# SSD scan: how the within-chunk decay matrix is formed from the running sums, on ScalarE and VectorE

A Trainium2 kernel in raw Bass, reviewed for correctness before it was run.

## The reference

~~~python
import math
import jax, jax.numpy as jnp
from jax import lax
import numpy as np
D_MODEL = 1024
BATCH = 1
SEQ = 128
DEPTH = 2
DEC_BATCH = 1
DEC_SEQ = 1024
PAST_LEN = 128
GRID_W = 64
N_MIXERS = 2
N_HYENA = (DEPTH + 1) // 2
N_SSD = DEPTH // 2
RMS_EPS = 1e-6
HY_SHORT_W = 3
HY_EMB = 33
HY_BANDS = (HY_EMB - 1) // 2
HY_HIDDEN = 64
HY_SHORT_DECAY_FRAC = 0.3
HY_LONG_DECAY_FRAC = 1.5
HY_DECAY_TARGET = 1e-2
HY_MAX_DECAY = math.log(HY_DECAY_TARGET) / HY_SHORT_DECAY_FRAC
HY_MIN_DECAY = math.log(HY_DECAY_TARGET) / HY_LONG_DECAY_FRAC
SSD_D_INNER = 2 * D_MODEL
SSD_HEAD_DIM = 64
SSD_HEADS = SSD_D_INNER // SSD_HEAD_DIM
SSD_GROUPS = 4
SSD_STATE = 128
SSD_CONV_W = 5
SSD_CHUNK = 128
SSD_XBC = SSD_D_INNER + 2 * SSD_GROUPS * SSD_STATE
SSD_IN = SSD_D_INNER + SSD_XBC + 2 * SSD_HEADS
N_EXPERTS = 16
EXPERT_FF = 1024
EC_FACTOR = 2
kernel_name = 'hybrid_hyena_ssd_expert_choice_dit_step'
def _rmsnorm(x, g):
    x32 = x.astype(jnp.float32)
    y = x32 * lax.rsqrt(jnp.mean(x32 * x32, axis=-1, keepdims=True) + RMS_EPS)
    return y.astype(x.dtype) * g
def _adaln(cond, ada_w, ada_b):
    m = jax.nn.silu(cond) @ ada_w + ada_b
    return jnp.split(m[:, None, :], 6, axis=-1)
def _modulate(h, shift, scale):
    return h * (1 + scale) + shift
def _dwconv(x, w, b):
    k, ch = w.shape
    y = lax.conv_general_dilated(x, w[:, None, :].astype(x.dtype), window_strides=(1,),
                                 padding=[(k // 2, k // 2)],
                                 dimension_numbers=('NWC', 'WIO', 'NWC'),
                                 feature_group_count=ch)
    return y + b
def _sincos_2d(rows, cols, d):
    q = d // 4
    omega = 1.0 / (10000.0 ** (jnp.arange(q, dtype=jnp.float32) / q))
    t = jnp.arange(rows * cols)
    er = (t // cols).astype(jnp.float32)[:, None] * omega[None, :]
    ec = (t % cols).astype(jnp.float32)[:, None] * omega[None, :]
    return jnp.concatenate([jnp.sin(er), jnp.cos(er), jnp.sin(ec), jnp.cos(ec)], axis=-1)
def _hyena_filters(length, f_w1, f_b1, f_w2, f_b2, f_w3, f_freq):
    t = jnp.linspace(0.0, 1.0, length, dtype=jnp.float32)[:, None]
    w = 2.0 * math.pi * jnp.arange(length, dtype=jnp.float32)[:, None] / length
    f = jnp.linspace(1e-4, HY_BANDS - 1, HY_BANDS, dtype=jnp.float32)[None, :]
    z = jnp.concatenate([t, jnp.cos(f * w), -jnp.sin(f * w)], axis=-1)
    h = jnp.sin(f_freq * (z @ f_w1 + f_b1))
    h = jnp.sin(f_freq * (h @ f_w2 + f_b2))
    h = (h @ f_w3).astype(jnp.float32)
    deltas = jnp.linspace(HY_MIN_DECAY, HY_MAX_DECAY, D_MODEL, dtype=jnp.float32)
    window = jnp.exp(-t * jnp.abs(deltas)[None, :])
    return h[:, :D_MODEL] * window, h[:, D_MODEL:] * window
def _bidir_long_conv(u, h_fwd, h_bwd, bias):
    b, length, ch = u.shape
    n = 2 * length
    k = jnp.concatenate([h_fwd, jnp.zeros((1, ch), jnp.float32), h_bwd[1:][::-1]], axis=0)
    kf = jnp.fft.rfft(k, n=n, axis=0)
    u32 = u.astype(jnp.float32)
    uf = jnp.fft.rfft(u32, n=n, axis=1)
    y = jnp.fft.irfft(uf * kf[None], n=n, axis=1)[:, :length]
    return (y + u32 * bias.astype(jnp.float32)).astype(u.dtype)
def _hyena_mixer(h, in_w, in_b, short_w, short_b, f_w1, f_b1, f_w2, f_b2, f_w3, f_freq, f_bias, out_w):
    length = h.shape[1]
    u = _dwconv(h @ in_w + in_b, short_w, short_b)
    x0 = u[..., :D_MODEL]
    x1 = u[..., D_MODEL:2 * D_MODEL]
    v = u[..., 2 * D_MODEL:]
    h_fwd, h_bwd = _hyena_filters(length, f_w1, f_b1, f_w2, f_b2, f_w3, f_freq)
    v = _bidir_long_conv(v * x1, h_fwd, h_bwd, f_bias)
    return (v * x0) @ out_w
def _ssd_scan(x, dt, a, bm, cm, init):
    b, length = x.shape[:2]
    nc = length // SSD_CHUNK
    q, g, r = SSD_CHUNK, SSD_GROUPS, SSD_HEADS // SSD_GROUPS
    x = x.reshape(b, nc, q, g, r, SSD_HEAD_DIM)
    dt = dt.reshape(b, nc, q, g, r)
    bm = bm.reshape(b, nc, q, g, SSD_STATE)
    cm = cm.reshape(b, nc, q, g, SSD_STATE)
    a_cum = jnp.cumsum(dt * a.reshape(g, r), axis=2)
    xdt = x * dt[..., None]
    seg = a_cum[:, :, :, None] - a_cum[:, :, None, :]
    causal = jnp.tril(jnp.ones((q, q), dtype=bool))[None, None, :, :, None, None]
    decay = jnp.exp(jnp.where(causal, seg, -jnp.inf))
    cb = jnp.einsum('bclgn,bcsgn->bclsg', cm, bm)
    y_diag = jnp.einsum('bclsgr,bcsgrp->bclgrp', cb[..., None] * decay, xdt)
    decay_end = jnp.exp(a_cum[:, :, -1:] - a_cum)
    chunk_states = jnp.einsum('bcsgn,bcsgrp->bcgrpn', bm, xdt * decay_end[..., None])
    chunk_decay = jnp.exp(a_cum[:, :, -1])
    def step(s, inp):
        st, dec = inp
        return s * dec[..., None, None] + st, s
    init_g = init.astype(jnp.float32).reshape(b, g, r, SSD_HEAD_DIM, SSD_STATE)
    final, starts = lax.scan(step, init_g, (jnp.moveaxis(chunk_states, 1, 0), jnp.moveaxis(chunk_decay, 1, 0)))
    starts = jnp.moveaxis(starts, 0, 1)
    y_off = jnp.einsum('bclgn,bcgrpn->bclgrp', cm, starts) * jnp.exp(a_cum)[..., None]
    y = (y_diag + y_off).reshape(b, length, SSD_HEADS, SSD_HEAD_DIM)
    return y, final.reshape(b, SSD_HEADS, SSD_HEAD_DIM, SSD_STATE)
def _flip(t):
    return jnp.flip(t, axis=1)
def _ssd_mixer(h, init_f, init_b, in_w, conv_w, conv_b, dt_bias, a_log, d_skip, norm_g, out_w):
    b, length, _ = h.shape
    proj = h @ in_w
    z = proj[..., :SSD_D_INNER]
    xbc = jax.nn.silu(_dwconv(proj[..., SSD_D_INNER:SSD_D_INNER + SSD_XBC], conv_w, conv_b))
    dt_raw = proj[..., SSD_D_INNER + SSD_XBC:]
    gn = SSD_GROUPS * SSD_STATE
    xh = xbc[..., :SSD_D_INNER].reshape(b, length, SSD_HEADS, SSD_HEAD_DIM).astype(jnp.float32)
    bm = xbc[..., SSD_D_INNER:SSD_D_INNER + gn].reshape(b, length, SSD_GROUPS, SSD_STATE).astype(jnp.float32)
    cm = xbc[..., SSD_D_INNER + gn:].reshape(b, length, SSD_GROUPS, SSD_STATE).astype(jnp.float32)
    dt = jax.nn.softplus(dt_raw.astype(jnp.float32).reshape(b, length, 2, SSD_HEADS) + dt_bias.astype(jnp.float32))
    a = -jnp.exp(a_log.astype(jnp.float32))
    y_f, s_f = _ssd_scan(xh, dt[:, :, 0], a[0], bm, cm, init_f)
    y_b, s_b = _ssd_scan(_flip(xh), _flip(dt[:, :, 1]), a[1], _flip(bm), _flip(cm), init_b)
    y = y_f + _flip(y_b) + d_skip.astype(jnp.float32)[:, None] * xh
    y = y.reshape(b, length, SSD_D_INNER) * jax.nn.silu(z.astype(jnp.float32))
    y = _rmsnorm(y, norm_g).astype(h.dtype)
    return y @ out_w, s_f, s_b
def _expert_choice_ffn(h, w_router, w_gate, w_up, w_down):
    b, length, _ = h.shape
    cap = EC_FACTOR * length // N_EXPERTS
    aff = jax.nn.softmax((h @ w_router).astype(jnp.float32), axis=-1)
    gate, idx = lax.top_k(jnp.swapaxes(aff, 1, 2), cap)
    bi = jnp.arange(b)[:, None, None]
    xe = h[bi, idx]
    hid = jax.nn.silu(jnp.einsum('becd,edf->becf', xe, w_gate)) * jnp.einsum('becd,edf->becf', xe, w_up)
    ye = jnp.einsum('becf,efd->becd', hid, w_down)
    return jnp.zeros_like(h).at[bi, idx].add((gate[..., None] * ye).astype(h.dtype))
def setup_inputs(seed: int = 0) -> dict:
    key = jax.random.key(seed)
    ks = iter(jax.random.split(key, 48))
    def nrm(shape, scale):
        return jax.random.normal(next(ks), shape, jnp.float32) * scale
    dt0 = jnp.exp(jax.random.uniform(next(ks), (N_SSD, 2, SSD_HEADS), jnp.float32,
                                     math.log(1e-3), math.log(1e-1)))
    return {
        'x_prompt': nrm((BATCH, SEQ, D_MODEL), 1.0),
        'x_sample': nrm((DEC_BATCH, DEC_SEQ, D_MODEL), 1.0),
        'state_ssd': nrm((DEC_BATCH, N_SSD, 2, SSD_HEADS, SSD_HEAD_DIM, SSD_STATE), 0.1),
        'c': nrm((DEC_BATCH, D_MODEL), 1.0),
        'c_ctx': nrm((D_MODEL,), 1.0),
        'norm_g': 1.0 + nrm((DEPTH, 2, D_MODEL), 0.05),
        'ada_w': nrm((DEPTH, D_MODEL, 6 * D_MODEL), 0.5 * D_MODEL ** -0.5),
        'ada_b': nrm((DEPTH, 6 * D_MODEL), 0.01),
        'hy_in_w': nrm((N_HYENA, D_MODEL, 3 * D_MODEL), D_MODEL ** -0.5),
        'hy_in_b': nrm((N_HYENA, 3 * D_MODEL), 0.01),
        'hy_short_w': nrm((N_HYENA, HY_SHORT_W, 3 * D_MODEL), HY_SHORT_W ** -0.5),
        'hy_short_b': nrm((N_HYENA, 3 * D_MODEL), 0.01),
        'hy_f_w1': nrm((N_HYENA, HY_EMB, HY_HIDDEN), HY_EMB ** -0.5),
        'hy_f_b1': nrm((N_HYENA, HY_HIDDEN), 0.1),
        'hy_f_w2': nrm((N_HYENA, HY_HIDDEN, HY_HIDDEN), HY_HIDDEN ** -0.5),
        'hy_f_b2': nrm((N_HYENA, HY_HIDDEN), 0.1),
        'hy_f_w3': nrm((N_HYENA, HY_HIDDEN, 2 * D_MODEL), 0.1 * HY_HIDDEN ** -0.5),
        'hy_f_freq': 1.0 + nrm((N_HYENA, HY_HIDDEN), 0.05),
        'hy_f_bias': nrm((N_HYENA, D_MODEL), 1.0),
        'hy_out_w': nrm((N_HYENA, D_MODEL, D_MODEL), D_MODEL ** -0.5),
        'ssd_in_w': nrm((N_SSD, D_MODEL, SSD_IN), D_MODEL ** -0.5),
        'ssd_conv_w': nrm((N_SSD, SSD_CONV_W, SSD_XBC), SSD_CONV_W ** -0.5),
        'ssd_conv_b': nrm((N_SSD, SSD_XBC), 0.01),
        'ssd_dt_bias': dt0 + jnp.log(-jnp.expm1(-dt0)),
        'ssd_A_log': jnp.log(jax.random.uniform(next(ks), (N_SSD, 2, SSD_HEADS), jnp.float32, 1.0, 16.0)),
        'ssd_D': 1.0 + nrm((N_SSD, SSD_HEADS), 0.05),
        'ssd_norm_g': 1.0 + nrm((N_SSD, SSD_D_INNER), 0.05),
        'ssd_out_w': nrm((N_SSD, SSD_D_INNER, D_MODEL), SSD_D_INNER ** -0.5),
        'moe_router': nrm((DEPTH, D_MODEL, N_EXPERTS), D_MODEL ** -0.5),
        'moe_w_gate': nrm((DEPTH, N_EXPERTS, D_MODEL, EXPERT_FF), D_MODEL ** -0.5),
        'moe_w_up': nrm((DEPTH, N_EXPERTS, D_MODEL, EXPERT_FF), D_MODEL ** -0.5),
        'moe_w_down': nrm((DEPTH, N_EXPERTS, EXPERT_FF, D_MODEL), EXPERT_FF ** -0.5),
        'final_norm_g': 1.0 + nrm((D_MODEL,), 0.05),
    }
def reference(x_prompt, x_sample, state_ssd, c, c_ctx, norm_g, ada_w, ada_b,
              hy_in_w, hy_in_b, hy_short_w, hy_short_b, hy_f_w1, hy_f_b1, hy_f_w2, hy_f_b2,
              hy_f_w3, hy_f_freq, hy_f_bias, hy_out_w,
              ssd_in_w, ssd_conv_w, ssd_conv_b, ssd_dt_bias, ssd_A_log, ssd_D, ssd_norm_g, ssd_out_w,
              moe_router, moe_w_gate, moe_w_up, moe_w_down, final_norm_g):
    rows = x_sample.shape[1] // GRID_W
    xp = x_prompt
    xs = x_sample + _sincos_2d(rows, GRID_W, D_MODEL).astype(x_sample.dtype)[None]
    new_ssd = []
    for i in range(DEPTH):
        sh1p, sc1p, g1p, sh2p, sc2p, g2p = _adaln(c_ctx[None, :], ada_w[i], ada_b[i])
        sh1s, sc1s, g1s, sh2s, sc2s, g2s = _adaln(c, ada_w[i], ada_b[i])
        hp = _modulate(_rmsnorm(xp, norm_g[i, 0]), sh1p, sc1p)
        hs = _modulate(_rmsnorm(xs, norm_g[i, 0]), sh1s, sc1s)
        j = i // N_MIXERS
        if i % N_MIXERS == 0:
            hy = (hy_in_w[j], hy_in_b[j], hy_short_w[j], hy_short_b[j], hy_f_w1[j], hy_f_b1[j],
                  hy_f_w2[j], hy_f_b2[j], hy_f_w3[j], hy_f_freq[j], hy_f_bias[j], hy_out_w[j])
            mp = _hyena_mixer(hp, *hy)
            ms = _hyena_mixer(hs, *hy)
        else:
            sp = (ssd_in_w[j], ssd_conv_w[j], ssd_conv_b[j], ssd_dt_bias[j], ssd_A_log[j],
                  ssd_D[j], ssd_norm_g[j], ssd_out_w[j])
            zeros = jnp.zeros((xp.shape[0], SSD_HEADS, SSD_HEAD_DIM, SSD_STATE), jnp.float32)
            mp, s_f, s_b = _ssd_mixer(hp, zeros, zeros, *sp)
            new_ssd.append(jnp.stack([s_f, s_b], axis=1))
            ms, _, _ = _ssd_mixer(hs, state_ssd[:, j, 0], state_ssd[:, j, 1], *sp)
        xp = xp + g1p * mp
        xs = xs + g1s * ms
        moe = (moe_router[i], moe_w_gate[i], moe_w_up[i], moe_w_down[i])
        xp = xp + g2p * _expert_choice_ffn(_modulate(_rmsnorm(xp, norm_g[i, 1]), sh2p, sc2p), *moe)
        xs = xs + g2s * _expert_choice_ffn(_modulate(_rmsnorm(xs, norm_g[i, 1]), sh2s, sc2s), *moe)
    y_prompt = _rmsnorm(xp, final_norm_g)
    y_sample = _rmsnorm(xs, final_norm_g)
    new_state_ssd = jnp.stack(new_ssd, axis=1)
    return (y_prompt, y_sample, new_state_ssd)
_drawn_inputs = setup_inputs
def setup_inputs(seed=0):
    import zlib
    import numpy as np
    out = dict(_drawn_inputs(seed))
    spreads = {}
    factors = {'state_ssd': 3.582,
     'hy_in_b': 4.124,
     'hy_short_b': 4.477,
     'hy_f_freq': 3.306,
     'ssd_conv_b': 3.818,
     'ssd_D': 8.0,
     'ssd_norm_g': 3.925}
    for name, (base, spread) in spreads.items():
        noise = np.random.default_rng([zlib.crc32(name.encode()), seed]).standard_normal(out[name].shape)
        drawn = base * np.exp(spread * noise) if base else spread * noise
        out[name] = __import__('jax').numpy.asarray(drawn.astype(out[name].dtype))
    for name, factor in factors.items():
        out[name] = (out[name] * factor).astype(out[name].dtype)
    return out
~~~

## The kernel before

This version produced NaN or inf:

~~~text
NonfiniteError: dt.float32@scan_cum_set+1152:[[6144, 128], [1, 128]]_acted has 3426 nonfinite elements, 20.91064453125%
~~~

Parts that the change does not touch are left out, as marked.

~~~python
from contextlib import ExitStack
import numpy as np
import concourse.bass as bass
from concourse import mybir
F32 = mybir.dt.float32
F32R = mybir.dt.float32r
U32 = mybir.dt.uint32
ALU = mybir.AluOpType
ACT = mybir.ActivationFunctionType
AX = mybir.AxisListType
P = 128
D = 1024
KD = D // P
TILES = 9
CTX_ROWS = 128
LAT = 1024
TOK = CTX_ROWS + LAT
CTX, LATENT = 0, 1
EPS = 1e-6
HALF = 512
HY_HID = 64
HY_EMB = 33
NFFT = 2 * LAT
HEADS = 32
HEAD = 64
INNER = 2 * D
GROUPS = 4
XBC_TILES = 24
Z_TILES = 16
EXPERTS = 16
CAP_LAT = 2 * LAT // EXPERTS
CAP_CTX = 2 * CTX_ROWS // EXPERTS
SLOTS = CAP_LAT + CAP_CTX
GAPPED = TOK + 2
LAT_AT = CTX_ROWS + 2
THIRD = TOK // 3
# ... lines 37 to 55 left out
class Mem:
# ... lines 57 to 62 left out
    def sb(self, name, shape, dt=F32):
        return self.ctx.enter_context(self.nc.sbuf_tensor(self.prefix + name, shape, dt))
    def psum(self, name="banks"):
        return self.ctx.enter_context(self.nc.psum_tensor(self.prefix + name, [P, 8, HALF], F32))
    def sem(self, name):
        sem = self.nc.alloc_semaphore(name=self.prefix + name)
        self.sems.append(sem)
        return sem
ADA_SLOTS = 4
ADA_K = KD // ADA_SLOTS
FRONT_PIECES = 4
F_ROW = 16
COND_PAD = 32
# ... lines 76 to 108 left out
def phase_front(nc, io, keep):
    mod = keep["modulation"]
    rows = mod.rows
    with ExitStack() as ctx:
        m = Mem(nc, ctx, "front_")
        RING = 3
# ... lines 115 to 119 left out
        HF = 3
# ... lines 121 to 155 left out
        PIECE_BANK = (3, 4, 3, 4)
        WEIGHTS_BEHIND = (2, 3)
        ACT_K = 5
        FIRST, SECOND = range(0, KD // 2), range(KD // 2, KD)
        THIRDS_BEHIND = {5: ((0, 0, FIRST),), 6: ((0, 0, SECOND),), 7: ((1, 0, FIRST),),
                         8: ((1, 0, SECOND), (0, 1, range(KD)), (1, 1, range(KD)))}
        PARAM_BANK, MOD_BANK = 7, 4
# ... lines 163 to 170 left out
        with nc.Block() as block:
# ... lines 172 to 202 left out
            def _(act):
# ... lines 204 to 216 left out
                def tile_evict(t):
# ... lines 218 to 222 left out
                    for k in range(0, ACT_K):
                        gain, shift = args(t, k)
                        act.activation(hf[:, t % HF, k, :], turned_x(k),
                                       ACT.Identity, bias=shift, scale=gain).then_inc(s_ea, 1)
                def tile_lead(t):
                    if t == 0:
# ... lines 229 to 295 left out
            def _(dve):
# ... lines 297 to 349 left out
                for t in range(TILES + 3):
# ... lines 351 to 363 left out
                    if t == 0:
                        filt.first_angle(dve, pb, 1)
def modulation_columns(dve, keep, layer, c, ks, shift, scale, s_gain):
    if shift is not None:
        dve.tensor_copy(keep["shift1"][:, layer, c, ks].rearrange("p (n j) -> p n j", j=4), shift).then_inc(s_gain, 1)
# ... lines 369 to 372 left out
def phase_norm(nc, io, keep, layer):
    x_rows = io["x_dram"].rearrange("(t p) d -> t p d", p=P)
    with ExitStack() as ctx:
        m = Mem(nc, ctx, f"norm{layer}_")
        RING = 4
# ... lines 378 to 380 left out
        HF = 3
# ... lines 382 to 384 left out
        LOADS_BEHIND, DT_SPLIT_AT, SPLIT_AT = RING - 1, 3, 4
        FIRST, SECOND = range(0, KD // 2), range(KD // 2, KD)
        THIRDS_BEHIND = {5: ((None, 0, FIRST),), 6: ((None, 0, SECOND),), 7: ((0, 0, FIRST),),
# ... lines 388 to 405 left out
        with nc.Block() as block:
# ... lines 407 to 416 left out
            def _(act):
# ... lines 418 to 428 left out
                def tile_evict(t):
# ... lines 430 to 432 left out
                    for k in range(0, 4):
                        gain, shift = args(t, k)
                        act.activation(hf[:, t % HF, k, :], pb[:, 6 + k // 4, (k % 4) * P:(k % 4 + 1) * P],
                                       ACT.Identity, bias=shift, scale=gain).then_inc(s_ea, 1)
                def tile_lead(t):
                    act.wait_ge(s_ea, 4 * t + 4)
# ... lines 439 to 517 left out
HY_PARTS = (1, 2, 0)
HY_TILES = 24
# ... lines 520 to 522 left out
def phase_hyena_in(nc, io, keep):
    mod = keep["modulation"]
    rows = mod.rows
    with ExitStack() as ctx:
# ... lines 527 to 556 left out
        LAST_BLOCK = HY_TILES // 3 - 1
        LAST = 2 * 12 - FRONT_PIECES
# ... lines 559 to 572 left out
        with nc.Block() as block:
# ... lines 574 to 604 left out
            def _(pe):
                def project(q):
                    pe.wait_ge(s_lo, q + 1)
                    if q >= 2:
                        pe.wait_ge(s_ev, q - 1)
                        pe.wait_ge(s_row, min(q - 1, LAST))
                    product3(pe, lambda piece: pb[:, bank(q) + piece, 0:THIRD],
                             (split[:, q % 2, 0, :, :], split[:, q % 2, 1, :, :]), lambda w_, k: w_[:, k, :],
# ... lines 613 to 639 left out
            def _(act):
                def evict(q):
# ... lines 642 to 653 left out
                    act.activation(pad[:, pd, THIRD + 3:GAPPED + 1].rearrange("p (a c) -> p a c", c=THIRD),
                                   pb[:, bank(q) + 1:bank(q) + 3, 0:THIRD], ACT.Identity, bias=bias).then_inc(s_ev, 1)
                    act.wait_ge(s_ev, q + 1)
                    act.activation(mid[:, pd, :], pad[:, pd, 1:1 + GAPPED], ACT.Identity,
                                   bias=prm[:, 2, 96 + part * 8 + blk:97 + part * 8 + blk],
                                   scale=prm[:, 2, 24 + part * 8 + blk:25 + part * 8 + blk]).then_inc(s_mid, 1)
                def lead(q):
                    act.wait_ge(keep["s_hy_w"][q % 3], 16 * (q // 3 + 1))
# ... lines 662 to 751 left out
TAPS = 2 * LAT + 2 * CTX_ROWS
TAP_TILES = TAPS // P
FOLD = TAPS // 2
ROUND = 1.5 * 2.0 ** 23
TWO_PI_HI = 6.28125
TWO_PI_LO = float(2 * np.pi - 6.28125)
PI_IN = 3.1415925
class Filter:
    PIECES = 3
    WIDTH = FOLD // PIECES
    def __init__(self, nc, m, io, filt, prm, columns, later, mod):
        self.io, self.filt, self.col = io, filt, columns
        self.bias, self.freq = [prm[:, 3, F_ROW + n:F_ROW + n + 1] for n in range(2)], prm[:, 3, F_ROW + 2:F_ROW + 3]
        with ExitStack() as until_lead:
            self.z, arg, turns = [until_lead.enter_context(nc.sbuf_tensor("filter_" + name, shape, F32)) for name, shape in
                                  (("clock", [HY_EMB, TAPS]), ("angle", [P, FOLD]), ("turns", [P, FOLD]))]
            mod.ahead = until_lead.enter_context(nc.sbuf_tensor("pieces_ahead", [P, FRONT_PIECES - 1, ADA_SLOTS, ADA_K, HALF], F32))
# ... lines 769 to 806 left out
    def first_angle(self, dve, pb, layer):
# ... lines 808 to 815 left out
        dve.tensor_scalar(arg[:, :].rearrange("p (a c) -> p a c", c=self.WIDTH), pb[:, 0:self.PIECES, 0:self.WIDTH],
                          self.freq, col[:, layer:1 + layer], ALU.mult, ALU.add).then_inc(self.s_first, 1)
    def other_angles(self, dve, layer):
        ch = Chain(dve, self.s_dve, 2 + 4 * layer)
# ... lines 820 to 824 left out
        ch.link(dve.scalar_tensor_tensor(arg[:, :], turns[:, :], -TWO_PI_LO, arg[:, :], ALU.mult, ALU.add))
        dve.tensor_scalar(arg[:, :], arg[:, :], PI_IN, -PI_IN, ALU.min, ALU.max).then_inc(self.s_arg, 1)
SQ = float(np.sqrt(0.5))
RE, IM = 0, 1
BLOCKS = 9
CTX_BLOCK = 8
ORDER = (CTX_BLOCK, 0, 1, 2, 3, 4, 5, 6, 7)
U_ORDER = (CTX_BLOCK, 2, 0, 3, 1, 4, 5, 6, 7)
EVEN_R = 5
PAIRS = (8, 0, 1, 2, 3, 4, 5, 6, 7)
WITH_ORIGIN = (8, 0)
INPUT_SUMS = (2, 3, 0, 1, 4, 5, 6, 7)
Y_SLOT = (0, 1, 7, 2, 3, 4, 5, 6, 8)
ODD_R = 7
GROUP_AT = (0, 1024, 2048, 5120, 8192)
FWD_SIZE = 11264
CONV_TILES = (("transforms", [P, FWD_SIZE]), ("window", [P, 2, HALF]), ("u", [P, TILES, HALF]),
              ("taps", [P, 2 * BLOCKS, HALF]), ("z", [P, 8, 2, HALF]), ("kf_ctx", [P, 2, HALF]))
FWD_PIECES = (0, 5120, 8192, FWD_SIZE)
INV_AT = (0, 2048, 5120)
def tap_tile(pair, back):
    return 16 + back if pair == 8 else pair + 8 * back
CT_HALF = HALF // P
# ... lines 848 to 859 left out
def phase_long_conv(nc, io, keep):
    with ExitStack() as ctx:
        m = Mem(nc, ctx, "conv_")
        with ExitStack() as rounded:
            rates, win_r, ut_r, taps_r, z_r, kf_ctx_r = [
                rounded.enter_context(nc.sbuf_tensor("conv_rounded_" + name, shape, F32R)) for name, shape in CONV_TILES]
# ... lines 866 to 908 left out
        DVE_STEPS = 12 + 2 + BLOCKS * 5 + 4 + CT_HALF * 15
# ... lines 910 to 915 left out
        with nc.Block() as block:
# ... lines 917 to 1033 left out
            def _(act):
                act.wait_ge(s_negt, 16)
                with act.Fori(0, 2) as h:
                    act.wait_ge(s_half, h * 64 + 64)
                    for n in range(TAP_TILES):
                        tt = tap_tile(PAIRS[n // 2], n % 2)
                        if n >= 2:
                            act.wait_ge(s_tap, h * TAP_TILES + (n - 1))
                        act.activation(win[:, n % 2, :], delta, ACT.Exp, scale=negt[:, tt:tt + 1]).then_inc(s_win, 1)
                        if n == 5:
                            act.activation(kf_ctx_r[:, :, :], taps[:, 16:18, :], ACT.Copy).then_inc(s_zh, 1)
# ... lines 1045 to 1236 left out
            def _(pool):
                for h in range(2):
                    if h:
                        pool.wait_ge(s_iv, h * CT_HALF)
                    for a, b in zip(FWD_PIECES, FWD_PIECES[1:]):
                        pool.dma_start(rates[:, a:b], io["fwd"][:, a:b]).then_inc(s_fwd, 16)
class Router:
    COLS = 32
    BATCHES = ((0, 5), (5, TILES))
# ... lines 1246 to 1317 left out
    def exps(self, act, n):
        a, b = self.BATCHES[n]
        act.wait_ge(self.s_sh, n + 1)
        act.activation(self.ex[:, a:b, :], self.lg[:, a:b, :], ACT.Exp).then_inc(self.s_ex, 1)
    def turn(self, pe, t):
        pe.wait_ge(self.s_h, t + 1)
# ... lines 1324 to 1385 left out
    def soft(self, dve, ch, n):
        a, b = self.BATCHES[n]
        dve.wait_ge(self.s_ex, n + 1)
        ch.link(dve.tensor_reduce(self.top[:, 1, a:b], self.ex[:, a:b, :], AX.X, ALU.add))
        ch.link(dve.reciprocal(self.top[:, 2, a:b], self.top[:, 1, a:b]))
# ... lines 1391 to 1396 left out
def phase_hyena_out(nc, io, keep):
    x_rows = io["x_dram"].rearrange("(t p) d -> t p d", p=P)
    with ExitStack() as ctx:
        m = Mem(nc, ctx, "hyout_")
        G_RING = 3
# ... lines 1402 to 1424 left out
        W_PIECES = 4
# ... lines 1426 to 1586 left out
PIECES = 6
# ... lines 1588 to 1591 left out
class Choice:
    def __init__(self, m, keep, pb):
        SEG = 64 + EXPERTS
# ... lines 1595 to 1613 left out
    def choose(self, dve, ch):
        SEG = 64 + EXPERTS
# ... lines 1616 to 1670 left out
def phase_route(nc, io, keep, layer):
    x_rows = io["x_dram"].rearrange("(t p) d -> t p d", p=P)
    h_rows = io["h_dram"].rearrange("(t p) d -> t p d", p=P)
    with ExitStack() as ctx:
        m = Mem(nc, ctx, f"route{layer}_")
        H_RING = 3
        COLS = 32
        BATCHES = ((0, 5), (5, TILES))
# ... lines 1679 to 1693 left out
        PART_BANK, SUM_BANK, TURN_BANK = 4, 6, 7
# ... lines 1695 to 1716 left out
        with nc.Block() as block:
# ... lines 1718 to 1746 left out
            def _(act):
# ... lines 1748 to 1766 left out
                def exps(n):
                    a, b = BATCHES[n]
                    act.wait_ge(s_sh, n + 1)
                    act.activation(ex[:, a:b, :], lg[:, a:b, :], ACT.Exp).then_inc(s_ex, 1)
                stats(0)
                stats(1)
# ... lines 1773 to 1832 left out
            def _(dve):
# ... lines 1834 to 1859 left out
                def soft(n):
                    a, b = BATCHES[n]
                    dve.wait_ge(s_ex, n + 1)
                    ch.link(dve.tensor_reduce(top[:, 1, a:b], ex[:, a:b, :], AX.X, ALU.add))
                    ch.link(dve.reciprocal(top[:, 2, a:b], top[:, 1, a:b]))
# ... lines 1865 to 1888 left out
QUARTER = D // 4
def phase_experts(nc, io, keep, layer):
    with ExitStack() as ctx:
# ... lines 1892 to 1923 left out
        LAT_BANK, CTX_BANK = (5, 4), 7
# ... lines 1925 to 2088 left out
R_DT, R_DA, R_CUM, R_W, R_TOT = range(5)
TRI_LE, TRI_GT, TRI_GE, TRI_LT = 1, 2, 3, 4
LAST_TILE = TILES - 1
DT_AT = INNER + XBC_TILES * P
SSD_RING = 3
TILES_IN = 40
LEAD_IN = 3
PERIOD = 9
STEPS = 7
CTX_SLOT = 7
# ... lines 2099 to 2119 left out
XBC_BEFORE = [sum(xbc_tile_of(p) is not None for p in range(q)) for q in range(TILES_IN + 1)]
STORED_BEFORE = [sum(16 if xbc_tile_of(p) is None else 32 for p in range(q % 2, q, 2)) for q in range(TILES_IN + 2)]
# ... lines 2122 to 2132 left out
GW = INNER // GROUPS
GH = HEADS // GROUPS
# ... lines 2135 to 2138 left out
FWD, BWD = 0, 1
U_TURN, U_LAST, U_DECAY, U_ROWS, U_GROUP, GROUP_UNITS = 0, 2, 3, 9, 12, 33
U_B, U_X, U_INIT, U_STEP = 0, (3, 7, 11, 14), (6, 10), 17
def phase_ssd_in(nc, io, keep):
    with ExitStack() as ctx:
# ... lines 2144 to 2185 left out
        ROW_PARTS = ((0, 4), (4, 8), (8, 9))
        PARTS = ((1, 5), (5, 9), (0, 1))
        def S(n):
            return work[0:2 * HEADS, n * TOK:(n + 1) * TOK]
        def bank(q):
            return 3 * (q % 2)
        def side(u):
            return pb[:, 6 + u % 2, :]
        def wait_empty(eng, u):
            if u >= 2:
                eng.wait_ge(s_side[u % 2], u // 2)
        def wait_taken(eng, u):
            eng.wait_ge(s_side[u % 2], u // 2 + 1)
        def unit(g, n):
            return U_GROUP + GROUP_UNITS * g + n
# ... lines 2201 to 2219 left out
        with nc.Block() as block:
# ... lines 2221 to 2277 left out
            def _(pe):
# ... lines 2279 to 2299 left out
                def cumulate(n):
                    left, back = ((TRI_LE, 0), (TRI_GE, 1), (TRI_GT, 0), (TRI_LT, 1), (None, 0), (None, 1))[n]
                    wait_empty(pe, U_DECAY + n)
                    pe.matmul(side(U_DECAY + n)[:, 0:TILES * HEADS], ones[:, :] if left is None else tri[:, left, :],
                              rates[:, :, R_DA, back * HEADS:(back + 1) * HEADS], start=True, stop=True).then_inc(s_unit, 1)
                def cumulate_rows(n):
                    wait_empty(pe, U_ROWS + n)
# ... lines 2307 to 2312 left out
                def turn(q, u, part):
                    pe.wait_ge(s_si, XBC_BEFORE[q] + 1)
                    wait_empty(pe, u)
                    for n, c in enumerate(range(*PARTS[part])):
                        ins = pe.transpose(side(u)[:, n * P:(n + 1) * P], out[:, q % 2, columns(c)], ident)
                    ins.then_inc(s_unit, 1)
                def turn_init(g, d):
# ... lines 2320 to 2322 left out
                    for j in range(4):
                        ins = pe.transpose(side(u)[:, j * P:(j + 1) * P], init[:, d, j, :], ident)
                    ins.then_inc(s_unit, 1)
                def contribute(g, s):
# ... lines 2327 to 2329 left out
                    for d in range(2):
# ... lines 2331 to 2334 left out
                        if s == CTX_SLOT:
                            for j in range(4):
                                ins = pe.matmul(side(u)[:, j * P:(j + 1) * P], xw[:, d, j * P:(j + 1) * P], b_rows,
                                                start=True, stop=True)
                        else:
                            ins = pe.matmul(side(u), b_rows, xw[:, d, :], start=True, stop=True)
                        ins.then_inc(s_unit, 1)
                def middle(q):
# ... lines 2343 to 2389 left out
                pe.wait_ge(s_dts, 2)
                product3(pe, lambda piece: pb[0:2 * HEADS, 3 + piece, 0:THIRD], (dt_split[:, 0, :, :], dt_split[:, 1, :, :]),
                         lambda w_, k: w_[:, k, :], keep["h_parts"], third, pieces=(2,)).then_inc(s_dt, 1)
                for q in range(TILES_IN):
# ... lines 2394 to 2400 left out
            def _(act):
# ... lines 2402 to 2415 left out
                def xbc_tile(q):
# ... lines 2417 to 2421 left out
                    act.activation(pad[:, b, 2:2 + CTX_ROWS], pb[:, bank(q), 0:CTX_ROWS], ACT.Copy)
                    act.activation(pad[:, b, LAT_AT + 2:THIRD + 4], pb[:, bank(q), CTX_ROWS:THIRD], ACT.Copy)
                    act.activation(pad[:, b, THIRD + 4:GAPPED + 2].rearrange("p (a c) -> p a c", c=THIRD),
                                   pb[:, bank(q) + 1:bank(q) + 3, 0:THIRD], ACT.Copy).then_inc(s_ev, 1)
                    act.wait_ge(s_ev, q + 1)
                    if n >= 2:
                        act.wait_ge(s_si, n - 1)
                    act.activation(mid[:, b, :], pad[:, b, 2:2 + GAPPED], ACT.Identity,
                                   bias=prm[:, 1, x:x + 1], scale=prm[:, 0, 2 * XBC_TILES + x:2 * XBC_TILES + x + 1]
                                   ).then_inc(s_mid, 1)
                def silu(q):
                    n = XBC_BEFORE[q]
                    act.wait_ge(s_cv, n + 1)
                    wait_out_free(act, q)
                    act.activation(out[:, q % 2, :], mid[:, n % 2, :], ACT.Silu).then_inc(s_si, 1)
                def decays(n):
                    u = U_DECAY + n
                    slot, back = ((R_CUM, 0), (R_CUM, 1), (None, 0), (None, 1), (R_TOT, 0), (R_TOT, 1))[n]
                    act.wait_ge(s_unit, u + 1)
                    cols = slice(back * HEADS, (back + 1) * HEADS)
                    dst = eend[:, :, cols] if slot is None else rates[:, :, slot, cols]
                    sums = side(u)[:, 0:TILES * HEADS].rearrange("p (a c) -> p a c", c=HEADS)
                    if slot == R_CUM:
                        act.activation(dst, sums, ACT.Identity, scale=-1.0).then_inc(s_side[u % 2], 1)
                    else:
                        act.activation(dst, sums, ACT.Exp).then_inc(s_side[u % 2], 1)
                def keep_rows(n):
                    u, (t0, t1) = U_ROWS + n, ROW_PARTS[n]
                    act.wait_ge(s_unit, u + 1)
                    act.activation(S(2)[:, t0 * P:t1 * P], side(u)[0:2 * HEADS, 0:(t1 - t0) * P], ACT.Copy).then_inc(s_side[u % 2], 1)
                def b_rows(g, part):
                    u, (c0, c1) = unit(g, U_B + part), PARTS[part]
                    act.wait_ge(s_unit, u + 1)
                    act.activation(brow[:, c0:c1, :].rearrange("p t c -> p (t c)"), side(u)[:, 0:(c1 - c0) * P], ACT.Copy
                                   ).then_inc(s_side[u % 2], 1)
                def x_rows(g, j, part):
                    u, (c0, c1) = unit(g, U_X[j] + part), PARTS[part]
                    act.wait_ge(s_unit, u + 1)
                    if j == 0 and part == 0:
                        if g:
                            act.wait_ge(s_xw, 16 * g)
                            act.wait_ge(s_xs, 16 * g)
                        else:
                            act.wait_ge(s_cr, 16)
                    act.activation(xrow[:, c0:c1, j * P:(j + 1) * P], side(u)[:, 0:(c1 - c0) * P].rearrange("p (t c) -> p t c", c=P),
                                   ACT.Copy).then_inc(s_side[u % 2], 1)
                def first_state(g, d):
                    u = unit(g, U_INIT[d])
                    act.wait_ge(s_unit, u + 1)
                    if g:
                        act.wait_ge(s_kept[d][0], 64 * g)
                        act.wait_ge(s_dec, 2 * STEPS * g)
                    act.activation(state[:, d, 0, :], side(u), ACT.Copy).then_inc(s_side[u % 2], 1)
                def ctx_end(g):
                    for d in range(2):
                        u = step_unit(g, CTX_SLOT, d)
                        act.wait_ge(s_unit, u + 1)
                        if g:
                            act.wait_ge(s_out, 64 * g)
                        act.activation(ctx_state[:, d, :, :].rearrange("p a c -> p (a c)"), side(u), ACT.Copy
                                       ).then_inc(s_side[u % 2], 1)
                def end(q):
                    if q == 2:
# ... lines 2485 to 2516 left out
                lead(1)
                ch.step(act.activation(hcol[:, 2:3], hcol[:, 1:2], ACT.Exp))
                act.wait_ge(s_dt, 1)
                act.activation(S(0).rearrange("p (a c) -> p a c", c=THIRD), pb[0:2 * HEADS, 3:6, 0:THIRD],
                               ACT.Identity, bias=hcol[:, 0:1]).then_inc(s_dv, 1)
                act.wait_ge(s_dv, 1)
                ch.link(act.activation(S(1), S(0), ACT.Abs))
                ch.link(act.activation(S(2), S(1), ACT.Exp, scale=-1.0))
                act.wait_ge(s_dve, 1)
                ch.step(act.activation(S(3), S(4), ACT.Ln))
# ... lines 2527 to 2538 left out
            def _(dve):
# ... lines 2540 to 2559 left out
                def keep_rates(which):
                    u = U_TURN + which
                    dve.wait_ge(s_unit, u + 1)
                    dve.tensor_copy(rates[:, 0:LAST_TILE, which, :], side(u).rearrange("p (a c) -> p a c", c=64)
                                    ).then_inc(s_side[u % 2], 1)
                def keep_last():
                    dve.wait_ge(s_unit, U_LAST + 1)
                    for which in range(2):
                        ins = dve.tensor_copy(rates[:, LAST_TILE, which, :], side(U_LAST)[:, which * 64:(which + 1) * 64])
                    ins.then_inc(s_side[U_LAST % 2], 1)
                def row_weights():
                    wait_taken(dve, U_DECAY + 2)
                    wait_taken(dve, U_DECAY + 3)
                    dve.tensor_tensor(rates[:, :, R_W, :], rates[:, :, R_DT, :], eend[:, :, :], ALU.mult).then_inc(s_rw, 1)
                def weigh(g, s, d):
                    c = chunk_of(s, d)
# ... lines 2576 to 2584 left out
                def decay(g, i, d):
# ... lines 2586 to 2591 left out
                    if 4 * g + (i + 1) // 2:
                        dve.wait_ge(s_kept[d][nxt], 16 * (4 * g + (i + 1) // 2))
                    h0 = d * HEADS + g * GH
                    dve.tensor_tensor(by_head(state[:, d, nxt, :]), by_head(state[:, d, now, :]),
                                      per_head(rates[:, c, R_TOT, h0:h0 + GH]), ALU.mult).then_inc(s_dec, 1)
                def add(g, i, d):
                    u, nxt = step_unit(g, i, d), (i + 1) % 2
                    dve.wait_ge(s_unit, u + 1)
                    dve.wait_ge(s_dec, 2 * STEPS * g + 2 * i + d + 1)
                    dve.tensor_tensor(state[:, d, nxt, :], state[:, d, nxt, :], side(u), ALU.add).then_inc(s_side[u % 2], 1)
                def slot(g, s):
                    for d in range(2):
                        add(g, s, d)
# ... lines 2605 to 2609 left out
                def middle(q):
# ... lines 2611 to 2617 left out
                    if j >= 6:
                        slot(g, 2 * (j - 6))
                    if j == 0:
                        slot(g - 1, 6)
                def end(q):
                    if q == 1:
# ... lines 2624 to 2628 left out
                    if j >= 6:
                        slot(g, 2 * (j - 6) + 1)
                rest(1)
                dve.wait_ge(s_act, 3)
# ... lines 2633 to 2679 left out
def phase_scan(nc, io, keep):
    x_rows = io["x_dram"].rearrange("(t p) d -> t p d", p=P)
    N = TILES * GROUPS
    RING = 3
    with ExitStack() as ctx:
        m = Mem(nc, ctx, "scan_")
        w = m.sb("w", [P, Z_TILES, D])
        cum = m.sb("cum", [P, RING, 2, GH, P])
        ec = m.sb("ec", [P, 2, 2 * GH, P])
        xg = m.sb("xg", [P, RING, GW])
        sg = m.sb("states", [P, RING, 2, GW])
        xbc = m.sb("xbc", [P, RING, 6, P])
        zg = m.sb("z", [P, RING, 4, P])
        xdt = m.sb("xdt", [P, 2, 2, GW])
        cbm = m.sb("cbm", [P, 2, 2, P])
        yc = m.sb("yc", [P, RING, 4, P])
        sq = m.sb("sq", [P, GROUPS, GW])
        part = m.sb("part", [P, 2, GW])
        red = m.sb("red", [P, P])
        ones = m.sb("ones", [P, 2])
        xr = m.sb("x", [P, 2, D])
        gate = m.sb("gate", [P, 2, D])
        tmp = m.sb("tmp", [P, D])
        st = m.sb("stats", [P, 2])
        pb = m.psum()
        s_w = [m.sem(f"w_in{g}") for g in range(GROUPS)]
        s_gate = m.sem("gate_in")
        s_cum = [m.sem(f"cum_in{b}") for b in range(RING)]
        s_in = [m.sem(f"group_in{b}") for b in range(RING)]
        s_x = [m.sem(f"x_in{b}") for b in range(2)]
        s_st = keep["s_scan_x_stored"]
        s_one = m.sem("ones_ready")
        s_gw = m.sem("w_scaled")
        s_cb = m.sem("cb_done")
        s_cbm = m.sem("cb_masked")
        s_e = m.sem("start_decay_ready")
        s_ex = m.sem("decays_ready")
        s_xdt = m.sem("x_weighted")
        s_ce = m.sem("c_decayed")
        s_mix = m.sem("mix_ready")
        s_y = m.sem("y_done")
        s_yk = m.sem("y_kept")
        s_zg = m.sem("gated")
        s_sq = m.sem("squared")
        s_pj = m.sem("projected")
        s_add = m.sem("partial_sums")
        s_red = m.sem("squares_summed")
        s_ss = m.sem("norm_summed")
        s_rt = m.sem("root")
        s_rcp = m.sem("inverse_root")
        s_pe = m.sem("projection_kept")
        s_sum = m.sem("x_summed")
        rates, ident, tri, prm = keep["rates"], keep["ident"], keep["tri"], keep["prm"]
        XT, BT, CT = slice(0, 4), 4, 5
        CB_BANK, STATS_BANK = 0, 5
        def y_bank(n):
            return 1 + n % 2
        def out_bank(t):
# ... lines 2738 to 2740 left out
        with nc.Block() as block:
            @block.sync
            def _(sp):
                def load(n):
                    t, g, r = n // GROUPS, n % GROUPS, n % RING
                    if n >= RING:
                        sp.wait_ge(s_zg, n - RING + 1)
                    src = bass.AP(io["row_dram"].tensor, (t * 2 * HEADS + g * GH) * P, [[0, P], [HEADS * P, 2], [1, GH * P]])
                    sp.dma_start(cum[:, r, :, :, :].rearrange("p d h l -> p d (h l)"), src).then_inc(s_cum[r], 16)
                    sp.dma_start(xbc[:, r, :, :], io["xbc_dram"][t, :, g, :, :]).then_inc(s_in[r], 16)
                    sp.dma_start(xg[:, r, :], io["xrow_dram"][t, :, g * GW:(g + 1) * GW]).then_inc(s_in[r], 16)
# ... lines 2752 to 2778 left out
            def _(pe):
# ... lines 2780 to 2798 left out
                def y(n):
                    t, r, b = n // GROUPS, n % RING, n % 2
                    pe.wait_ge(s_mix, n + 1)
                    if t:
                        pe.wait_ge(s_ce, n - GROUPS + 1)
                    if n >= 2:
                        pe.wait_ge(s_yk, 4 * (n - 1))
                    kinds = [(xdt[:, b, d, :], cum[:, r, d, :, :]) for d in range(2)]
                    if t:
                        kinds = [(sg[:, r, d, :], ec[:, b, d * GH:(d + 1) * GH, :]) for d in range(2)] + kinds
                    for j in range(4):
                        for i, (left, right) in enumerate(kinds):
# ... lines 2811 to 2826 left out
                    if n + 1 < N:
                        cb(n + 1)
                    if 1 <= n <= N:
                        project(n - 1)
                    if n >= 5 and n % 4 == 1:
                        norm(n // 4 - 1)
            @block.scalar
            def _(act):
                def start_decays(n):
                    r, b = n % RING, n % 2
                    act.wait_ge(s_cum[r], 16 * (n // RING + 1))
                    act.wait_ge(s_y, n - 1)
                    act.activation(ec[:, b, :, :], cum[:, r, :, :, :].rearrange("p d h l -> p (d h) l"), ACT.Exp).then_inc(s_e, 1)
                def decays(n):
                    t, g, r = n // GROUPS, n % GROUPS, n % RING
                    act.wait_ge(s_cum[r], 16 * (n // RING + 1))
                    if t:
                        act.wait_ge(s_e, n - GROUPS + 1)
                    for d in range(2):
                        for h in range(GH):
                            col = d * HEADS + g * GH + h
                            ins = act.activation(cum[:, r, d, h, :], cum[:, r, d, h, :], ACT.Exp,
                                                 bias=rates[:, t, R_CUM, col:col + 1])
                    ins.then_inc(s_ex, 1)
                def square(n):
                    t, g = n // GROUPS, n % GROUPS
                    act.wait_ge(s_zg, n + 1)
                    if t:
                        act.wait_ge(s_red, t)
                    act.activation(sq[:, g, :], yc[:, n % RING, :, :].rearrange("p a l -> p (a l)"), ACT.Square).then_inc(s_sq, 1)
                def root(t):
                    act.wait_ge(s_ss, t + 1)
                    if t:
                        act.wait_ge(s_rcp, t)
                    act.activation(st[:, 0:1], pb[:, STATS_BANK, 0:1], ACT.Sqrt, bias=keep["eps"][:, 0:1], scale=1.0 / INNER
                                   ).then_inc(s_rt, 1)
                for n in range(N + 3):
                    if n < N:
                        decays(n)
                    if GROUPS <= n + 1 < N:
                        start_decays(n + 1)
                    if 1 <= n <= N:
                        square(n - 1)
                    if n >= 6 and n % 4 == 2:
                        root(n // 4 - 1)
            @block.vector
            def _(dve):
                def prepare(n):
                    t, g, r, b = n // GROUPS, n % GROUPS, n % RING, n % 2
                    dve.wait_ge(s_in[r], group_in(n))
                    if n >= 2:
                        dve.wait_ge(s_y, n - 1)
                    x4 = by_head(xg[:, r, :]).unsqueeze(1).broadcast_to([P, 2, GH, HEAD])
                    dt4 = rates[:, t, R_DT, :].rearrange("p (d h) -> p d h", d=2)[:, :, g * GH:(g + 1) * GH].unsqueeze(3
                                                                                      ).broadcast_to([P, 2, GH, HEAD])
                    dve.tensor_tensor(xdt[:, b, :, :].rearrange("p d (h c) -> p d h c", c=HEAD), x4, dt4, ALU.mult).then_inc(s_xdt, 1)
                    if t:
                        dve.tensor_tensor(ec[:, b, :, :], ec[:, b, :, :], xbc[:, r, CT:CT + 1, :].broadcast_to([P, 2 * GH, P]),
                                          ALU.mult).then_inc(s_ce, 1)
                    dve.wait_ge(s_cb, n + 1)
                    dve.tensor_tensor(cbm[:, b, :, :], pb[:, CB_BANK, 0:P].unsqueeze(1).broadcast_to([P, 2, P]),
                                      tri[:, TRI_LE:TRI_GE + 1:2, :], ALU.mult).then_inc(s_cbm, 1)
                def gating(n):
                    t, g, r = n // GROUPS, n % GROUPS, n % RING
                    dve.wait_ge(s_y, n + 1)
                    if n >= RING:
                        dve.wait_ge(s_pj, n - RING + 1)
                        dve.wait_ge(s_sq, n - RING + 1)
                    for j in range(4):
                        k = 4 * g + j
                        dve.scalar_tensor_tensor(yc[:, r, j, :], xbc[:, r, j, :], keep["d_skip"][:, k:k + 1],
                                                 pb[:, y_bank(n), j * P:(j + 1) * P], ALU.mult, ALU.add).then_inc(s_yk, 1)
                    dve.wait_ge(s_yk, 4 * n + 4)
                    dve.tensor_tensor(yc[:, r, :, :], yc[:, r, :, :], zg[:, r, :, :], ALU.mult).then_inc(s_zg, 1)
                def mix(n):
                    r, b = n % RING, n % 2
                    dve.wait_ge(s_ex, n + 1)
                    dve.wait_ge(s_cbm, n + 1)
                    for d in range(2):
                        ins = dve.scalar_tensor_tensor(cum[:, r, d, :, :], cum[:, r, d, :, :], 1.0,
                                                       cbm[:, b, d, :].unsqueeze(1).broadcast_to([P, GH, P]), ALU.min, ALU.mult)
                    ins.then_inc(s_mix, 1)
                def scale_w(g):
                    dve.wait_ge(s_w[g], 16)
                    for k in range(4 * g, 4 * g + 4):
                        dve.tensor_scalar(w[:, k, :], w[:, k, :], prm[:, 1, XBC_TILES + k:XBC_TILES + k + 1], None, ALU.mult
                                          ).then_inc(s_gw, 1)
                def residual(t):
                    dve.wait_ge(s_rt, t + 1)
                    dve.reciprocal(st[:, 1:2], st[:, 0:1]).then_inc(s_rcp, 1)
                    dve.wait_ge(s_rcp, t + 1)
                    dve.wait_ge(s_pj, 4 * t + 4)
                    if t < 2:
                        dve.wait_ge(s_gate, 16 * (t + 1))
                    if t:
                        dve.wait_ge(s_sum, t)
                    b = out_bank(t)
                    dve.scalar_tensor_tensor(tmp[:, :], pb[:, b:b + 2, :].rearrange("p a c -> p (a c)"), st[:, 1:2],
                                             gate[:, CTX if t == 0 else LATENT, :], ALU.mult, ALU.mult).then_inc(s_pe, 1)
                    dve.wait_ge(s_x[t % 2], 16 * (t // 2 + 1))
                    dve.wait_ge(s_pe, t + 1)
                    dve.tensor_tensor(xr[:, t % 2, :], xr[:, t % 2, :], tmp[:, :], ALU.add).then_inc(s_sum, 1)
                def sum_squares(t):
# ... lines 2930 to 2953 left out
def phase_final(nc, io, keep):
    x_rows = io["x_dram"].rearrange("(t p) d -> t p d", p=P)
    with ExitStack() as ctx:
# ... lines 2957 to 2968 left out
        with nc.Block() as block:
            @block.sync
            def _(sp):
# ... lines 2972 to 2975 left out
                for t in range(TILES):
                    sp.wait_ge(s_y, t + 1)
                    dst = io["y_prompt"][0] if t == 0 else io["y_sample"][0, (t - 1) * P:t * P, :]
                    sp.dma_start(dst, x[:, t, :]).then_inc(s_out, 16)
                sp.wait_ge(s_out, 16 * TILES)
            @block.scalar
            def _(act):
                for t in range(TILES):
                    act.wait_ge(s_x[t], 16)
                    act.activation(squares[:, t, :], x[:, t, :], ACT.Square, accum_out=st[:, t, 0:1]).then_inc(s_sq, 1)
                    act.wait_ge(s_sq, t + 1)
                    act.activation(st[:, t, 1:2], st[:, t, 0:1], ACT.Sqrt, bias=keep["eps"][:, 0:1], scale=1.0 / D
                                   ).then_inc(s_root, 1)
            @block.vector
# ... lines 2990 to 2997 left out
def build(nc, io):
    with ExitStack() as ctx:
        m = Mem(nc, ctx)
        tri = m.sb("tri", [P, 5, P])
        keep = {
# ... lines 3003 to 3010 left out
            "s_const": ctx.enter_context(nc.semaphore("const_in")),
# ... lines 3012 to 3028 left out
        with nc.sbuf_tensor("hyena_rounded_work", [P, KD * D], F32R) as rounded:
# ... lines 3030 to 3043 left out
        with ExitStack() as inner:
# ... lines 3045 to 3056 left out
            keep["h_parts"] = [inner.enter_context(nc.sbuf_tensor(f"h0_{part}", [P, KD, TOK], F32R))
# ... lines 3058 to 3065 left out
        with ExitStack() as ssd:
            keep["rates"] = ssd.enter_context(nc.sbuf_tensor("rates", [P, TILES, 5, 2 * HEADS], F32))
            with ExitStack() as inner:
                keep["h_parts"] = [inner.enter_context(nc.sbuf_tensor(f"h1_{part}", [P, KD, TOK], F32R))
# ... lines 3070 to 3137 left out
INPUTS = ["x_prompt", "x_sample", "state_ssd", "c", "c_ctx", "norm_g", "ada_w", "ada_b",
# ... lines 3139 to 3142 left out
OUTPUTS = {"y_prompt": (1, CTX_ROWS, D), "y_sample": (1, LAT, D), "new_state": (1, 1, 2, HEADS, HEAD, 128)}
SCRATCH = {"vec_dram": (2, 2, 4, D), "x_dram": (TOK, D), "h_dram": (TOK, D),
# ... lines 3145 to 3147 left out
def lay_out(nc, inputs):
    arrays = {f"in_{n}": np.ascontiguousarray(inputs[n]) for n in INPUTS}
    arrays.update({f"in_{n}": a for n, a in shape_constants().items()})
    io = {n[3:]: nc.dram_tensor(n, a.shape, F32, kind="ExternalInput").ap() for n, a in arrays.items()}
    io.update({n: nc.dram_tensor(f"out_{n}", s, F32, kind="ExternalOutput").ap() for n, s in OUTPUTS.items()})
    io.update({n: nc.dram_tensor(n, s, F32, kind="Internal").ap() for n, s in SCRATCH.items()})
# ... lines 3154 to 3163 left out
~~~

## The change

The within-chunk decays are the exponentials of differences of running sums, and only the causal half of each matrix is wanted. The column sums are now kept with their own sign. ScalarE forms `relu(cum_s - cum_l)` per head and then one `exp(-x)` over all sixteen heads and directions, so no exponent is ever positive. VectorE then needs only one broadcast multiply by the masked C·B product, in place of two clamped multiplies.

~~~diff
--- before.py
+++ after.py
@@ -2439,13 +2439,10 @@
                     slot, back = ((R_CUM, 0), (R_CUM, 1), (None, 0), (None, 1), (R_TOT, 0), (R_TOT, 1))[n]
                     act.wait_ge(s_unit, u + 1)
                     cols = slice(back * HEADS, (back + 1) * HEADS)
                     dst = eend[:, :, cols] if slot is None else rates[:, :, slot, cols]
-                    sums = side(u)[:, 0:TILES * HEADS].rearrange("p (a c) -> p a c", c=HEADS)
-                    if slot == R_CUM:
-                        act.activation(dst, sums, ACT.Identity, scale=-1.0).then_inc(s_side[u % 2], 1)
-                    else:
-                        act.activation(dst, sums, ACT.Exp).then_inc(s_side[u % 2], 1)
+                    act.activation(dst, side(u)[:, 0:TILES * HEADS].rearrange("p (a c) -> p a c", c=HEADS),
+                                   ACT.Copy if slot == R_CUM else ACT.Exp).then_inc(s_side[u % 2], 1)
                 def keep_rows(n):
                     u, (t0, t1) = U_ROWS + n, ROW_PARTS[n]
                     act.wait_ge(s_unit, u + 1)
                     act.activation(S(2)[:, t0 * P:t1 * P], side(u)[0:2 * HEADS, 0:(t1 - t0) * P], ACT.Copy).then_inc(s_side[u % 2], 1)
@@ -2712,8 +2709,9 @@
         s_gw = m.sem("w_scaled")
         s_cb = m.sem("cb_done")
         s_cbm = m.sem("cb_masked")
         s_e = m.sem("start_decay_ready")
+        s_fx = m.sem("exponents_ready")
         s_ex = m.sem("decays_ready")
         s_xdt = m.sem("x_weighted")
         s_ce = m.sem("c_decayed")
         s_mix = m.sem("mix_ready")
@@ -2844,11 +2842,13 @@
                         act.wait_ge(s_e, n - GROUPS + 1)
                     for d in range(2):
                         for h in range(GH):
                             col = d * HEADS + g * GH + h
-                            ins = act.activation(cum[:, r, d, h, :], cum[:, r, d, h, :], ACT.Exp,
-                                                 bias=rates[:, t, R_CUM, col:col + 1])
-                    ins.then_inc(s_ex, 1)
+                            ins = act.activation(cum[:, r, d, h, :], cum[:, r, d, h, :], ACT.Relu,
+                                                 bias=rates[:, t, R_CUM, col:col + 1], scale=-1.0)
+                    ins.then_inc(s_fx, 1)
+                    act.wait_ge(s_fx, n + 1)
+                    act.activation(cum[:, r, :, :, :], cum[:, r, :, :, :], ACT.Exp, scale=-1.0).then_inc(s_ex, 1)
                 def square(n):
                     t, g = n // GROUPS, n % GROUPS
                     act.wait_ge(s_zg, n + 1)
                     if t:
@@ -2901,12 +2901,10 @@
                 def mix(n):
                     r, b = n % RING, n % 2
                     dve.wait_ge(s_ex, n + 1)
                     dve.wait_ge(s_cbm, n + 1)
-                    for d in range(2):
-                        ins = dve.scalar_tensor_tensor(cum[:, r, d, :, :], cum[:, r, d, :, :], 1.0,
-                                                       cbm[:, b, d, :].unsqueeze(1).broadcast_to([P, GH, P]), ALU.min, ALU.mult)
-                    ins.then_inc(s_mix, 1)
+                    dve.tensor_tensor(cum[:, r, :, :, :], cum[:, r, :, :, :], cbm[:, b, :, :].unsqueeze(2).broadcast_to([P, 2, GH, P]),
+                                      ALU.mult).then_inc(s_mix, 1)
                 def scale_w(g):
                     dve.wait_ge(s_w[g], 16)
                     for k in range(4 * g, 4 * g + 4):
                         dve.tensor_scalar(w[:, k, :], w[:, k, :], prm[:, 1, XBC_TILES + k:XBC_TILES + k + 1], None, ALU.mult
~~~

## The check

The check is the build for the chip, then a run in the instruction-level simulator with its race detector on. The run must end, and the outputs must be finite and agree with the reference within bounds. The ways it can end:

A. it passes
B. a data race: two accesses to the same memory (SBUF, PSUM or DRAM) that nothing orders, a PSUM bank conflict among them
C. a semaphore race: a wait that different increments can meet, or an increment or clear that is not ordered with a wait and can change what the wait sees
D. deadlock or hang: instructions wait on each other for ever, whether the build finds the cycle, the simulator stops, or the run times out
E. NaN or inf turns up in an output or on the way
F. wrong values: finite, but they differ from the reference by more than the check allows
G. a read of memory that was never written or still holds another tile's data, or an access out of bounds
H. the build refuses the kernel: no space, an operand or instruction that the hardware rules do not allow, or a check of the builder such as low-precision accumulation
I. the chip stops the program with an error

## The review, before the run

**Formula and sign.** The partition of `cum` is the source step s and the free axis is l. The row sums come by a broadcast DMA from `row_dram`, and the bias is `rates[:, t, R_CUM, col:col+1]`.
- The old code stored `-cum` (`Identity, scale=-1.0`) and added it. The new code stores `cum` (`ACT.Copy`) and uses `scale=-1.0` on the row, giving `relu(cum_s - cum_l)`. The second pass gives `exp(-relu(...)) = exp(min(0, cum_l - cum_s))`.
- Forward, `TRI_LE` sums k ≤ m, and every `dt*a` is negative. For l ≥ s the argument is therefore non-negative and survives the Relu.
- Backward, `TRI_GE` mirrors this.
- The other half becomes exp(0) = 1 and is zeroed by `cbm`, masked with `tri[:, TRI_LE:TRI_GE + 1:2, :]`.
- Both writer and visible reader of `R_CUM` changed sign together. No other reader is shown; `row_weights` and `decay` use `eend`, `R_DT` and `R_TOT`.

**Inf.** The earlier overflow was `exp` of a large positive off-causal difference, written before the `min`. The exponent is now at most 0, so this instruction writes values between 0 and 1. The Relu output is a finite difference of finite sums.

**Order inside `decays`.** Sixteen Relus write disjoint [P, 128] rows in place. The last increments `s_fx`, and `act.wait_ge(s_fx, n + 1)` precedes the `Exp` over the whole slot.
- ScalarE is a strict FIFO, so the last completion covers the first fifteen. `xbc_tile` relies on the same form: three writes to `pad`, one `s_ev`, a wait, then a read.
- `s_fx` gains 1 per trip for n = 0..35. Only ScalarE increments it, so the wait cannot be met early or missed.

**Raw sums read before being overwritten.** `start_decays(n)` reads `cum[:, r]`. For t > 0, `decays(n)` waits for `s_e >= n - GROUPS + 1`. The first `start_decays` is n = 4, giving count 1 = 4 - 4 + 1.

**Handover to VectorE and PE.** `s_ex` now sits on the final `Exp`, so `mix` sees finished data.
- `s_mix` still rises by one per n, which fits `pe.wait_ge(s_mix, n + 1)`.
- Slot reuse is unchanged: `load(n)` waits `s_zg >= n - RING + 1`, which follows y(n-3), the last reader of that `cum` slot.
- `cbm[:, b]` is rewritten only after `s_y >= n - 1`, so after mix(n-2) and y(n-2).

**Shapes.** `cbm[:, b, :, :].unsqueeze(2)` is [P, 2, 1, P], broadcast to [P, 2, 8, 128], equal to `cum[:, r]`. That is a partition plus three free dims with one zero step. `prepare` already issues a `tensor_tensor` with such an operand (`dt4`). The `Exp` operand is contiguous, 2048 elements per partition. All operands start at partition 0.

**PSUM side in `phase_ssd_in`.** `decays(n)` keeps its wait on `s_unit`, its source bank and one increment of `s_side[u % 2]`. Only function and scale differ, and `ACT.Copy` from PSUM is used throughout the phase.

**Resources.** No new buffer. There is one more semaphore, made through `m.sem`, so it joins the phase's list with the others. The scan holds about forty against the 256 that the Trainium skill (its overview page) gives per core.

**Numerics.** Rows and columns come from separate matmuls, so the diagonal may differ by rounding. The Relu clips one side, and the other gives a factor just below 1. Strongly negative arguments go to 0.

**Least trusted place.** A reader of `R_CUM` in omitted lines that still expects the negated sums would give wrong values. After that comes the scan's later course and the phases behind it, which the earlier run may not have reached. The edit touches neither, and nothing visible points at a fault there.

Chances: A 0.88, B 0.03, C 0.01, D 0.01, E 0.02, F 0.03, G 0.005, H 0.01, I 0.005.

Forecast: A

## The result

The version failed with a data race.

~~~text
RaceCondition: Single-core race (core 0)
READ(scan_ec) without proper synchronization with prior op WRITE(scan_ec) which is Activation instruction #1158, but this READ is only synchronized with Activation instructions through #1157.
Prior Instruction I-16061 : ACT Activation wait:S[scan_y_done]>=3 out=[dt.float32@scan_ec_set:[[4096, 128], [1, 2048]]] in=[dt.float32@scan_cum_set+2048:[[6144, 128], [1, 2048]], 0, 1, 0] func=ActivationFunctionType.Exp  update:S[scan_start_decay_ready]++1
Current Instruction I-16998 : DVE TensorTensor out=[dt.float32@scan_ec_set:[[4096, 128], [1, 2048]]] in=[dt.float32@scan_ec_set:[[4096, 128], [1, 2048]], dt.float32@scan_xbc_set+1408:[[2304, 128], [0, 16], [1, 128]]] op=AluOpType.mult  update:S[scan_c_decayed]++1
~~~

## The repair

A later version passed the same check. Against the failing version:

~~~diff
--- before.py
+++ after.py
@@ -2875,18 +2875,19 @@
                     t, g, r, b = n // GROUPS, n % GROUPS, n % RING, n % 2
                     dve.wait_ge(s_in[r], group_in(n))
                     if n >= 2:
                         dve.wait_ge(s_y, n - 1)
                     x4 = by_head(xg[:, r, :]).unsqueeze(1).broadcast_to([P, 2, GH, HEAD])
                     dt4 = rates[:, t, R_DT, :].rearrange("p (d h) -> p d h", d=2)[:, :, g * GH:(g + 1) * GH].unsqueeze(3
                                                                                       ).broadcast_to([P, 2, GH, HEAD])
                     dve.tensor_tensor(xdt[:, b, :, :].rearrange("p d (h c) -> p d h c", c=HEAD), x4, dt4, ALU.mult).then_inc(s_xdt, 1)
                     if t:
+                        dve.wait_ge(s_e, n - GROUPS + 1)
                         dve.tensor_tensor(ec[:, b, :, :], ec[:, b, :, :], xbc[:, r, CT:CT + 1, :].broadcast_to([P, 2 * GH, P]),
                                           ALU.mult).then_inc(s_ce, 1)
                     dve.wait_ge(s_cb, n + 1)
                     dve.tensor_tensor(cbm[:, b, :, :], pb[:, CB_BANK, 0:P].unsqueeze(1).broadcast_to([P, 2, P]),
                                       tri[:, TRI_LE:TRI_GE + 1:2, :], ALU.mult).then_inc(s_cbm, 1)
                 def gating(n):
                     t, g, r = n // GROUPS, n % GROUPS, n % RING
                     dve.wait_ge(s_y, n + 1)
                     if n >= RING:
~~~

## Why

The race is on `ec`, the start-decay buffer of `phase_scan`. The lines that hold it are outside the diff: `start_decays` on ScalarE and `prepare` on VectorE.

**Which trip.**
- The ScalarE instruction in the message carries `wait:S[scan_y_done]>=3`. `start_decays(n)` has `act.wait_ge(s_y, n - 1)`, so n = 4.
- The offsets agree. `cum` slot r = 4 % 3 = 1 starts at 2048, and `ec` slot b = 4 % 2 = 0 starts at 0.
- The reader uses `scan_xbc_set+1408`, which is slot 1 (768) plus `CT` (5 × 128 = 640). That is `prepare(4)`.
- Both are first of their kind. `start_decays` begins at n = 4, and `prepare` touches `ec` only under `if t:`.

**What orders the two.** `start_decays(n)` ends in `.then_inc(s_e, 1)`. `prepare(n)` waits on `s_in[r]` and `s_y >= n - 1`, then multiplies `ec[:, b, :, :]` in place without waiting on `s_e`. At n = 4 both instructions are gated by `s_y >= 3`, so `s_y` orders neither after the other. In the printed code `s_e` is waited on only in `decays`, on ScalarE itself.

**Why "through #1157".**
- In ScalarE trip 3 the code issues `decays(3)` and then `start_decays(4)`, since `GROUPS <= n + 1 < N`. The last instruction of `decays(3)` is the new whole-slot `Exp`, which raises `s_ex` to 4.
- `mix(3)` waits for `s_ex >= 4`. `mix(4)` would wait for 5, and `decays(4)` comes after `start_decays(4)`, so `mix(4)` would cover the `ec` write. But `mix(4)` needs `s_cbm >= 5`, which `prepare(4)` itself raises after its `ec` multiply.
- The best cover that `s_ex` can give `prepare(4)` is therefore the instruction just before `start_decays(4)`. That fits #1157 against #1158. The VectorE loop order is among omitted lines, so naming `mix(3)` as the source is an inference.

**Old or new.** `prepare` and `start_decays` are the same before and after the change. The old `decays` also ended on the instruction that raised `s_ex`, just before `start_decays`. The missing order was therefore already in the printed code. The earlier run stopped first on a non-finite `Exp` result at `scan_cum_set+1152`, which is slot 0, d = 1, h = 1. That is a trip with n a multiple of 3; the message does not say which. With that overflow gone, the run reported this race instead.

**The repair.** It is one line in `prepare`, `dve.wait_ge(s_e, n - GROUPS + 1)`, placed before the `ec` multiply. `start_decays(4)` brings `s_e` to 1 and `start_decays(n)` brings it to n - 3, which equals n - GROUPS + 1, so the wait asks for exactly the write that is read. In the printed code only ScalarE raises `s_e`, in program order. This is a true data dependency made explicit, so it cures the race and does not merely silence the checker.

The repair diff has no other line. The version with it passed the same check with the Relu form, the sign change, `s_fx` and the broadcast multiply kept, so none of those was at fault.

## On a chip

Yes, harm is possible: VectorE could multiply bytes of `ec` that the `Exp` has not yet written, or the `Exp` could land over the finished product, and the carried-state term of `y` would then be wrong. This rests on the code and on the Trainium skill's architecture overview, which says the engines run in parallel, synchronise only through semaphores, and that unsynchronised access to shared memory is a real hazard. How often the timing would go wrong on silicon is not shown.

## The review in hindsight

The review met `s_e` and stopped one step short. Under "Raw sums read before being overwritten" it counted `s_e >= n - GROUPS + 1` in `decays` correctly. That wait only keeps ScalarE from overwriting `cum` before `start_decays` has read it.

The review never asked who reads what `start_decays` writes. `ec` does not appear in it as a buffer with a writer and a reader, although `prepare` was quoted for its `dt4` shape. A few lines further down, `prepare` reads `ec[:, b, :, :]` with waits on `s_in` and `s_y` alone. Looking for a VectorE wait on `s_e` before that line would have shown the gap.

The closing sentence, "The edit touches neither, and nothing visible points at a fault there", assumed that unedited code was sound. The review had just allowed that the earlier run may not have reached it, so that code had not been proved by a run. Both ends of the race were printed.

The checks on sign, clamping, `s_fx`, shapes and `s_mix` held: the repaired version kept all of those lines and passed.

## What to carry to other kernels

When a change removes an early failure, the code after that failure point may be running for the first time, so unchanged lines there need the same review as the edit. For each buffer that one engine writes and another reads, find the consumer's own wait on the producer's semaphore, or a chain of waits that leads from the write to a point before the read; a wait for that semaphore on the producing engine does not by itself order the consumer. A wait that both sides share, such as `s_y >= n - 1` here, releases them together and orders neither. A later wait that would cover the write transitively does not help if the read comes before it.
